# A change to a kernel

A Trainium2 kernel in raw Bass. Each change is traced through the code before it is run; then its result is given, and at the end why.

## The inputs

From the reference program:

~~~python
D_MODEL = 1024
BATCH = 1
SEQ = 256
DEPTH = 1
N_FOX_HEADS = 8
FOX_HEAD_DIM = 64
FOX_WIDTH = N_FOX_HEADS * FOX_HEAD_DIM
N_DIFF_HEADS = 4
DIFF_QK_DIM = 64
DIFF_V_DIM = 2 * DIFF_QK_DIM
DIFF_QK_WIDTH = N_DIFF_HEADS * 2 * DIFF_QK_DIM
DIFF_WIDTH = N_DIFF_HEADS * DIFF_V_DIM
MIX_WIDTH = FOX_WIDTH + DIFF_WIDTH
IN_SIZES = (FOX_WIDTH, FOX_WIDTH, FOX_WIDTH, N_FOX_HEADS,
            DIFF_QK_WIDTH, DIFF_QK_WIDTH, DIFF_WIDTH)
IN_WIDTH = sum(IN_SIZES)
IN_SPLITS = tuple(int(v) for v in np.cumsum(IN_SIZES)[:-1])
ROPE_THETA = 500000.0
ROPE_DIM = DIFF_QK_DIM // 4
D_FF = 2816
FFN_RESIDUAL_WEIGHT = 0.5
Q_BLOCK = 128
RMS_EPS = 1e-6
HG_HEADS = 8
HG_DK = 128
HG_DV = 128
HG_WIDTH = HG_HEADS * HG_DK
HG_CHUNK = 64
AT_HEADS = 8
AT_DH = 128
AT_WIDTH = AT_HEADS * AT_DH
MOBA_BLOCK = 256
MOBA_TOPK = 3
Q_CHUNK = 16
REL_BUCKETS = 32
REL_MAX_DIST = 128
D_FF_2 = -(-8 * D_MODEL // (3 * 256)) * 256
N_BRANCH = 2
NORM_EPS = 1e-6
IN_COLS = sum(IN_SIZES_2)
def setup_inputs(seed=0):
    out = dict(first_inputs(seed))
    for name, value in second_inputs(seed + 1).items():
        if name != "x":
            out[name + "_2"] = value
    return out
def setup_inputs(seed=0):
    import zlib
    import numpy as np
    out = dict(_drawn_inputs(seed))
    spreads = {}
    factors = {'ffn1_post_g': 3.858,
     'mix_post_g': 3.547,
     'fox_forget_b': 8.0,
     'diff_lambda_q1': 8.0,
     'diff_subln_g': 4.626,
     'ffn2_pre_g': 5.476,
     'ffn2_post_g': 7.928,
     'attn_norm_g_2': 5.625,
     'hg_out_norm_g_2': 8.0,
     'q_norm_g_2': 8.0,
     'k_norm_g_2': 8.0,
     'rel_bias_table_2': 5.003,
     'ffn_norm_g_2': 5.363}
    for name, (base, spread) in spreads.items():
        noise = np.random.default_rng([zlib.crc32(name.encode()), seed]).standard_normal(out[name].shape)
        drawn = base * np.exp(spread * noise) if base else spread * noise
        out[name] = __import__('jax').numpy.asarray(drawn.astype(out[name].dtype))
    for name, factor in factors.items():
        out[name] = (out[name] * factor).astype(out[name].dtype)
    return out
~~~

## The kernel

This version passes the check below. Parts that the changes do not touch are left out, as marked.

~~~python
from contextlib import ExitStack
import numpy as np
import concourse.bass as bass
from concourse import mybir
F32 = mybir.dt.float32
F32R = mybir.dt.float32r
BF16 = mybir.dt.bfloat16
U8 = mybir.dt.uint8
ALU = mybir.AluOpType
ACT = mybir.ActivationFunctionType
AX = mybir.AxisListType.X
P = 128
S = 256
TT = S // P
D = 1024
KT = D // P
D_FF = 2816
FC = 256
NC = D_FF // FC
BLK = 512
RING = 3
PIECE = 2048
# ... lines 23 to 25 left out
REL_BUCKETS, REL_MAX_DIST = 32, 128
# ... lines 27 to 31 left out
TOEP = 384
AUG = 64 + 2
FQ, FK, FV, DQ, DK, DV, MIX = (512 * n for n in range(7))
# ... lines 35 to 48 left out
T_FFN1, T_WIN, T_WOUT, T_FFN2, T_WIN2, T_WHG, T_WAT, T_WOUT2, T_FFN3 = range(9)
# ... lines 50 to 52 left out
FILLS = [DIFF_FIRST if u == T_WOUT else BY_HALF if u in (T_FFN1, T_WOUT2) else BY_TILE for u in range(9)]
C_ID, C_TRI, C_ONES, C_MASK, C_COS, C_SIN, C_SAME = 0, 128, 256, 384, 512, 528, 544
C_END = 608
# ... lines 56 to 71 left out
G_TURN, G_QG, G_KG, G_GAM, G_END = 0, 72, 73, 74, 90
def constants():
    c = np.zeros((P, C_END), np.float32)
    row, col = np.arange(P)[:, None], np.arange(P)[None, :]
    c[:, C_ID:C_ID + P] = row == col
    c[:, C_TRI:C_TRI + P] = row <= col
    c[:, C_ONES:C_ONES + P] = 1.0
    c[:, C_MASK:C_MASK + P] = np.where(col > row, MASKED, 0.0)
    inv = np.float32(ROPE_THETA) ** (-np.arange(0, 16, 2, dtype=np.float32) / np.float32(16))
    ang = np.arange(S, dtype=np.float32)[:, None] * inv[None, :].astype(np.float32)
    for t in range(TT):
        c[:, C_COS + 8 * t:C_COS + 8 * t + 8] = np.cos(ang[t * P:(t + 1) * P])
        c[:, C_SIN + 8 * t:C_SIN + 8 * t + 8] = np.sin(ang[t * P:(t + 1) * P])
    c[:, C_SAME:C_SAME + HALF] = row % HALF == np.arange(HALF)[None, :]
    lv = np.zeros((P, N_RADIX, QN), np.float32)
    for r, m in enumerate(RADIX):
        for i, (at, n) in enumerate(((QX, 3 * m), (QY, 2 * m), (QZ, m))):
            of_block = (np.arange(n * HALF // (4 * m)) // n)[None, :]
            lv[:, r, at:at + of_block.size] = (row % HALF // (4 * m) == of_block) & (row // m % 4 == i)
    dist = 255 - np.arange(S)
    exact = REL_BUCKETS // 2
    nf = np.maximum(dist, 1).astype(np.float32)
    large = exact + (np.log(nf / exact) / np.log(REL_MAX_DIST / exact) * (REL_BUCKETS - exact)).astype(np.int32)
    bucket = np.where(dist < exact, dist, np.minimum(large, REL_BUCKETS - 1))
    hot = (np.arange(REL_BUCKETS)[:, None] == bucket[None, :]).astype(np.float32)
    return c, lv, hot
def per(ap, m):
# ... lines 99 to 105 stand in the diff
        def sem(name):
            return ctx.enter_context(nc.semaphore(name))
        level = sb("level", [P, N_RADIX, QN], U8)
        id16 = sb("id16", [P, P], BF16)
        mx = sb("mx", [P, 8])
        nmx = sb("nmx", [P, 8])
        x = sb("x", [P, TT, D])
        raw = sb("raw", [P, RING, PIECE])
        whi = sb("whi", [P, RING, PIECE], F32R)
        wlo = sb("wlo", [P, RING, PIECE], F32R)
        act_in = sb("act_in", [P, KT, 2, S], F32R)
        act_hi, act_lo = act_in[:, :, 0, :], act_in[:, :, 1, :]
        xs = sb("xs", [P, TT, D])
        tmp = sb("tmp", [P, 2, BLK])
        junk = sb("junk", [P, D], BF16)
        post = sb("post", [P, D])
        with nc.sbuf_tensor("proj_rounded", [P, TT, PROJ], F32R) as proj_rounded:
            pass
        proj = sb("proj", [P, TT, PROJ])
        with ExitStack() as ffn_part:
            sil, hid = (ffn_part.enter_context(nc.sbuf_tensor(n, [P, TT, FC], F32)) for n in ("sil", "hid"))
# ... lines 127 to 129 left out
        q_sb = sb("att_q", [P, 2, S])
        k_sb = sb("att_k", [P, 2, S])
        e_sb = sb("att_e", [P, 2, 3 * P])
        pT_sb = sb("att_pT", [P, 2, 3 * P])
        dec_sb = sb("att_dec", [P, 2, 3 * P])
        fixed = sb("fixed", [P, G_END + C_END])
# ... lines 136 to 147 stand in the diff
        lam = sb("lam", [P, 8])
        sums = sb("sums", [P, 62])
        post_ms = sb("post_ms", [P, TT])
        ms = sb("ms", [P, 32])
        rstd = sb("rstd", [P, 60])
        warm = sb("warm", [P, 5])
        den = sb("den", [P, 4])
        rden = sb("rden", [P, 12])
        acc = ctx.enter_context(nc.psum_tensor("acc", [P, TT, 2, BLK], F32))
        gu = ctx.enter_context(nc.psum_tensor("gu", [P, TT, BLK], F32))
        tp = ctx.enter_context(nc.psum_tensor("tp", [P, 2, BLK], F32))
        def block_banks(g):
            b = g - 6
            if b < 6:
                return [gu, acc[:, 0, :, :], acc[:, 1, :, :], acc[:, 0, :, :], tp, acc[:, 0, :, :]][g] if b < 0 else \
                    [gu, acc[:, 0, :, :], acc[:, 1, :, :]][b % 3]
            return [gu, tp][b % 2] if b < 14 else [acc[:, 0, :, :], tp][b % 2]
        def evac_n(g):
            return g + 1 - (4 if g > 7 else 0)
        def head_banks(n):
            return [acc[:, 1, :, :], gu, acc[:, 0, :, :], acc[:, 1, :, :], gu, acc[:, 0, :, :], acc[:, 1, :, :], tp][n]
        def head_places(tile, at, i):
            return tile[:, :, at + i * P:at + (i + 1) * P]
        FORMER = {3: 1, 5: 3, 14: 12, 15: 13, 16: 14, 17: 15, 18: 16, 19: 17, 21: 19, 22: 20, 23: 21}
        def right_of(ap, m):
            return ap.rearrange("p (b two m) -> p b two m", two=2, m=m)[:, :, 1, :]
# ... lines 174 to 180 stand in the diff
        raw_in = [sem(f"raw_in{s}") for s in range(RING)]
        hi_ready, lo_ready, piece_used = sem("hi_ready"), sem("lo_ready"), sem("piece_used")
        row_product, row_copied, row_padded = sem("row_product"), sem("row_copied"), sem("row_padded")
        row_out, rows_spread, bias_in, post_in = sem("row_out"), sem("rows_spread"), sem("bias_in"), sem("post_in")
        dve_setup, act_setup = sem("dve_setup"), sem("act_setup")
        src_ready, turn_full, turn_scaled = sem("src_ready"), sem("turn_full"), sem("turn_scaled")
        act_hi_ready, act_lo_ready = sem("act_hi_ready"), sem("act_lo_ready")
# ... lines 188 to 240 left out
        turned = acc[:, 1, :, :]
        def pair(p):
            return (1, 0, 2)[p // 4], p % 4
        def score_banks(p):
            return tp if p in (4, 6) else gu
# ... lines 246 to 249 left out
        def late_half(p, h):
            return gu[:, h, 0:S] if pair(p)[0] == 1 else late(p)[:, h * S:(h + 1) * S]
        def early_half(p, h):
            return gu[:, h, S:S + P] if pair(p)[0] == 1 else early(p)[:, h * P:(h + 1) * P]
        def late_both(p):
            return gu[:, :, 0:S] if pair(p)[0] == 1 else heads(late(p), 2)
        def early_both(p):
            return gu[:, :, S:S + P] if pair(p)[0] == 1 else heads(early(p), 2)
        def o_place(p, h, t):
            if pair(p)[0] == 0:
                return score_banks(p)[:, 1, S + (2 * h + t) * 64:S + (2 * h + t + 1) * 64]
            if pair(p)[0] == 1:
                return gu[:, 1 - t, 0:P]
            return gu[:, 0, (2 * h + t) * P:(2 * h + t + 1) * P]
        def wout_banks(b):
            return (acc[:, 0, :, :], tp)[b]
        def total(m, t, b):
            return wout_banks(b)[:, t, :] if m == 1 else acc[:, t, b, :]
# ... lines 268 to 292 left out
        def fill_bank(u, i):
            if u == T_WOUT:
                return (gu if i < 2 else acc[:, 1, :, :])[:, i % 2, :]
            return {T_FFN2: acc[:, 1, :, :], T_WHG: acc[:, 1, :, :], T_WOUT2: gu}.get(u, tp)[:, i % 2, :]
# ... lines 297 to 303 stand in the diff
        def first_gain(i, a):
            at = G_TURN + 4 * FILLS[T_FFN1][i][1] + a
            return cols[:, at:at + 1]
        def scaled_n(f):
# ... lines 308 to 312 left out
        X_TURNS = [T_FFN1, T_WIN, T_FFN2, T_WIN2, T_FFN3]
        def last_hT(h, t):
            return h[:, 2 * t:2 * t + 2, P:2 * P]
        gate, row = tmp[:, 0, :].rearrange("p (a n) -> p a n", a=2), tmp[:, 1, 0:S]
        turned_rstd, turned_hid = acc[:, 1, 0, 0:S], acc[:, 1, 1, :].rearrange("p (a n) -> p a n", a=2)
# ... lines 318 to 328 left out
        for name in ("pre0", "post0", "pre1", "diff", "post1", "pre2", "post2", "pre3", "moba_q", "moba_k", "hg",
# ... lines 330 to 332 left out
            elif name in ("moba_q", "moba_k"):
# ... lines 334 to 378 left out
        def _(sp):
            def load(k, r, parts):
                if k >= RING:
                    sp.wait_ge(lo_ready, k - RING + 1 + 3 * r)
                for dst, src in parts:
                    sp.dma_start(dst, src).then_inc(raw_in[k % RING], 16)
            def gate_up(f, k, r, c, j):
                dst = raw[:, k % RING, :].rearrange("p (k n) -> p k n", k=4)
                load(k, r, [(dst[:, :, w * FC:(w + 1) * FC],
                             m.rearrange("(k p) n -> p k n", p=P)[:, 4 * j:4 * j + 4, bass.ds(c * FC, FC)])
                            for w, m in enumerate((wg_d[f], wu_d[f]))])
            def gate_or_up(w, k, r, c):
                dst = raw[:, k % RING, :].rearrange("p (k n) -> p k n", k=KT)
                load(k, r, [(dst[:, 4 * a:4 * a + 4, :],
                             w.rearrange("(k p) n -> p k n", p=P)[:, 4 * a:4 * a + 4, bass.ds(c * FC, FC)])
                            for a in range(2)])
            def down(f, k, r, c):
                dst = raw[:, k % RING, :].rearrange("p (k n) -> p k n", k=2)
                load(k, r, [(dst[:, w, :], wd_d[f][bass.ds(c * FC + w * P, P), :]) for w in range(2)])
            def x_part(t, h):
                sp.dma_start(x[:, t, h * BLK:(h + 1) * BLK], x_d[t * P:(t + 1) * P, h * BLK:(h + 1) * BLK])\
                  .then_inc(x_in[2 * t + h], 16)
            def half_piece(j, a):
                dst = raw[:, j, :].rearrange("p (k n) -> p k n", k=4)
# ... lines 403 to 413 stand in the diff
                x_part(1, 1)
                half_piece(1, 1)
            def ffn(f, n0):
                if f == 0:
# ... lines 418 to 421 left out
                gate_or_up(wg_d[f], n0 + 2, 0, 1)
                if f == 0:
                    sp.dma_start(fixed[:, G_END + P:], fixed_d[:, G_END + P:]).then_inc(fixed_in, 16)
                gate_or_up(wu_d[f], n0 + 3, 0, 1)
                down(f, n0 + 4, 0, 0)
                with sp.Fori(2, NC - 1) as c:
                    gate_or_up(wg_d[f], n0 + 5, c - 2, c)
                    down(f, n0 + 6, c - 2, c - 1)
                    gate_or_up(wu_d[f], n0 + 7, c - 2, c)
# ... lines 431 to 435 left out
            def wide(w, k, r, col, j):
                dst = raw[:, k % RING, :].rearrange("p (k n) -> p k n", k=4)
                src = w.rearrange("(k p) n -> p k n", p=P)
                load(k, r, [(dst[:, 2 * a:2 * a + 2, :], src[:, 4 * j + 2 * a:4 * j + 2 * a + 2, bass.ds(col, BLK)])
# ... lines 440 to 447 left out
            def post_gain(m):
                if m:
                    sp.wait_ge(x_half, 2 * TT * m)
                else:
                    sp.wait_ge(dve_setup, 1)
                sp.dma_start(post[:, :], post_d[m:m + 1, :].to_broadcast([P, D])).then_inc(post_in, 16)
# ... lines 454 to 466 left out
            for n in range(HG_PIECES):
                gate_or_up(win2_d, N_WIN2 + 4 + n, 0, (HF if n < 4 else HQ) // FC + n % 4)
            with sp.Fori(2, 6) as i:
# ... lines 470 to 474 left out
            for t in range(TT):
                for b in range(2):
                    for c in range(2 if t and b else 1):
                        sp.wait_ge(x_half, bank_n(4, t, b) + c)
                        at = slice(b * BLK + c * S, b * BLK + (c + 1) * S) if t and b else slice(b * BLK, (b + 1) * BLK)
                        sp.dma_start(out_d[t * P:(t + 1) * P, at], x[:, t, at]).then_inc(out_in, 16)
            sp.wait_ge(out_in, 16 * (2 * TT + 1))
        @block.tensor
        def _(pe):
# ... lines 484 to 518 left out
            def turn_by_rows(banks, a, src):
                for n in range(2):
                    at = slice(64 * n, 64 * n + 64)
                    mm = pe.transpose(banks[:, n, 64 * a:64 * a + 64], src[at, :], idn[at, at])
                return mm
            def fill(u, i, src):
# ... lines 525 to 528 left out
                for a in range(4):
                    mm = pe.transpose(fill_bank(u, i)[:, a * P:(a + 1) * P], src(t, 4 * h + a), idn)
                mm.then_inc(turn_full, 1)
            def fills(u, src, *which):
                for i in which:
                    fill(u, i, src)
# ... lines 535 to 541 left out
            def warm_up(n):
                for _ in range(n):
                    pe.matmul(gu[:, 1, :], junk[:, 0:P], junk[:, 0:BLK], start=True, stop=True)
            def first_block():
                u = T_FFN1
                def turn(i):
                    t, h = FILLS[u][i]
                    pe.wait_ge(x_in[2 * t + h], 16)
# ... lines 550 to 560 stand in the diff
                    pe.matmul(gu[:, t, :], hi, w_hi, start=j == 0 and a == 0, stop=False)
                    pe.matmul(gu[:, t, :], lo, w_hi, start=False, stop=False)
                    if rests is not None:
                        pe.wait_ge(*rests)
                    return pe.matmul(gu[:, t, :], hi, w_lo, start=False, stop=j == 1 and a == 3)
                pe.wait_ge(warm_ready, 1)
                warm_up(7)
# ... lines 568 to 584 stand in the diff
                pe.wait_ge(part_hi, 3)
                product(0, 0, 2, rests=(part_lo, 3))
                pe.wait_ge(hi_ready, 1)
# ... lines 588 to 593 stand in the diff
                pe.wait_ge(part_hi, 4)
                product(1, 0, 0, rests=(part_lo, 4))
                product(1, 0, 1)
                pe.wait_ge(hi_ready, 2)
                product(1, 0, 2, rests=(lo_ready, 2))
# ... lines 599 to 623 left out
            def ffn(f, n0, u_next):
# ... lines 625 to 631 left out
                def turn_last(t):
                    pe.wait_ge(h_ready, h0 + 2 * NC - 1 + t)
                    for a in range(2):
                        mm = pe.transpose(gu[:, t, a * P:(a + 1) * P], hid[:, t, a * P:(a + 1) * P], idn)
# ... lines 636 to 655 left out
                def down(k, r, hT, first, t, ends=False):
# ... lines 657 to 659 left out
                    for a in range(2):
                        for b in range(2):
                            mm = three(acc[:, t, b, :], *hT(a, t), w_hi[:, a, b * BLK:(b + 1) * BLK],
# ... lines 663 to 666 left out
                def last_down(k, t):
# ... lines 668 to 670 left out
                    for b in range(2):
                        if t and b and u_next is None:
                            for c in range(2):
                                at = slice(b * BLK + c * S, b * BLK + (c + 1) * S)
                                for a in range(2):
                                    mm = three(gu[:, c, 0:S], *of_last(a, t), w_hi[:, a, at], w_lo[:, a, at],
# ... lines 677 to 679 left out
                        for a in range(2):
                            mm = three(acc[:, t, b, :], *of_last(a, t), w_hi[:, a, b * BLK:(b + 1) * BLK],
# ... lines 682 to 709 left out
                half(k + 1, 0, tp, 1, 0).then_inc(gu_first, 1)
# ... lines 711 to 988 left out
            pe.matmul(tp[:, 1, P:S], f[1], tri, start=False, stop=True).then_inc(decay_sum, 1)
# ... lines 990 to 1077 left out
            for b in range(2):
                half(N_WOUT2 + 2 + b, 0, acc[:, :, b, :], 1, 0, T_WOUT2).then_inc(acc_bank, 1)
# ... lines 1080 to 1088 left out
        def _(act):
            def hi(k, r=0):
# ... lines 1091 to 1095 left out
                act.activation(split_weights(k)[0], raw[:, k % RING, :], ACT.Copy).then_inc(hi_ready, 1)
            def fills(u, *which):
                if u in TURN_AFTER:
                    act.wait_ge(piece_used, TURN_AFTER[u])
                for i in which:
                    f = turn_n(u) + i
                    act.wait_ge(turn_scaled, scaled_n(f))
                    act.activation(turned_place(u, *FILLS[u][i])[0], heads(tmp[:, f % 2, :], 4), ACT.Copy)\
                       .then_inc(act_hi_ready, 1)
# ... lines 1105 to 1138 left out
            def ffn(f, n0, n1):
                h0, s0, t0 = 2 * f * NC, 2 * f * (NC - 2), f * (2 * NC - 1)
                def edge_silu(k, c, t):
# ... lines 1142 to 1147 left out
                    act.activation(sil[:, t, :], (tp if c else gu)[:, t, 0:FC], ACT.Silu, scale=rstd[:, t:t + 1])                       .then_inc(sil_ready, 1)
# ... lines 1149 to 1152 left out
                def hidden(c, a):
                    act.wait_ge(h_ready, h0 + 2 * c + 1 + a)
                    act.activation(hT_hi[:, a, :], hid[:, a, :], ACT.Copy).then_inc(hT_hi_ready, 1)
# ... lines 1156 to 1166 left out
                act.activation(row, turned_rstd, ACT.Copy).then_inc(rstd_row, 1)
                act.wait_ge(hT_full, 3 * f + 1)
                act.activation(hT_hi[:, :, :], turned_hid, ACT.Copy).then_inc(hT_hi_ready, 1)
# ... lines 1170 to 1191 left out
                for t in range(TT):
# ... lines 1193 to 1195 left out
                    act.activation(last_hT(act_hi, t), heads(gu[:, t, 0:S], 2), ACT.Copy).then_inc(hT_hi_ready, 1)
            def evac(g, used, dst):
                act.wait_ge(piece_used, used)
                src = block_banks(g)[:, 0, :]
# ... lines 1200 to 1212 left out
            def q_out(p):
                kind, i = pair(p)
                act.wait_ge(qkT_full, p + 1)
                if kind == 1:
                    act.activation(q_sb[:, 0, :], turned[:, 0, 0:S], ACT.Copy, scale=FOX_SCALE).then_inc(qT_ready, 1)
# ... lines 1218 to 1224 left out
            def exps(p):
# ... lines 1226 to 1229 left out
                src = logits(p)
# ... lines 1231 to 1247 left out
            def weights_out(p):
# ... lines 1249 to 1252 left out
                act.activation(pT_sb[:, 0, 0:n], turned[:, 0, 0:n], ACT.Copy).then_inc(pT_a, 1)
            def diff_and_fox():
                def first_out(p):
# ... lines 1256 to 1258 left out
                    act.activation(proj[:, 0, MIX + BLK + p * P:MIX + BLK + (p + 1) * P], o_place(p, 0, 0), ACT.Copy,
                                   scale=rden[:, n + 2:n + 3]).then_inc(o_first, 1)
                def squares(i):
                    act.wait_ge(o_out, i + 1)
                    act.wait_ge(o_first, i + 1)
                    for t in range(TT):
                        src = proj[:, t, MIX + BLK + i * P:MIX + BLK + (i + 1) * P]
                        n = 2 * i + t
                        ins = act.activation(junk[:, n * P:(n + 1) * P], src, ACT.Square, accum_out=sums[:, 2 + n:3 + n])
# ... lines 1268 to 1311 left out
            def rounded_out(p):
                act.wait_ge(pv_done, p + 1)
                act.activation(attn_hi(p - 8), heads(gu[:, 0, :], 2), ACT.Copy).then_inc(attn_hi_ready, 1)
# ... lines 1315 to 1337 left out
                    for h in here[2]:
                        after(n0, g0, h)
                return here[1]
            def load_table(n, function):
# ... lines 1342 to 1364 stand in the diff
                act.dma_start(row_d, proj[0:8, 0, 0:TOEP]).then_inc(row_out, 16)
# ... lines 1366 to 1383 stand in the diff
            first_hi(1, 2, 2)
            fills(T_FFN1, 3)
            hi(2)
            ffn(0, N_FFN1, N_WIN)
            act.wait_ge(row_out, 16)
            act.dma_start(skew_d.rearrange("(p h n) -> p h n", p=P, h=8),
                          row_d.rearrange("(o h) n -> o h n", o=1).to_broadcast([P, 8, TOEP])).then_inc(rows_spread, 16)
# ... lines 1391 to 1419 left out
            act.activation(head_row, tp[:, 0, 0:S], ACT.Copy).then_inc(rstd_row, 1)
# ... lines 1421 to 1439 left out
            def spread(r, t):
# ... lines 1441 to 1445 left out
                for i, at in ((1, QY), (0, QX), (2, QZ)):
                    n = (3 - i) * m
                    place = hg_queries(t)[:, :, at:at + n * HALF // (4 * m)].rearrange("p h (b n) -> p h b n", n=n)
                    ins = act.activation(place[:, :, :, 0:m], q[:, :, :, (i + 1) * m:(i + 2) * m], ACT.Copy)
# ... lines 1450 to 1465 left out
            def unpack(t):
                act.wait_ge(hg_copied, product_n(N_RADIX - 1, t))
                for a in range(2):
                    at = slice(a * HALF, (a + 1) * HALF)
                    ins = act.activation(attnT[at, 2 * t, :, at], heads(packed(t)[at, :], 8), ACT.Copy)
# ... lines 1471 to 1473 left out
            for t in range(TT):
                act.activation(attnT[0:HALF, 2 * t, :, HALF:P], heads(acc[t * HALF:(t + 1) * HALF, 0, 0, :], 8), ACT.Copy)\
# ... lines 1476 to 1485 left out
            act.activation(attnT[:, 1, :, :], heads(acc[:, 0, :, :].rearrange("p b n -> p (b n)"), 8), ACT.Copy)\
# ... lines 1487 to 1491 left out
            for t in range(TT):
                act.wait_ge(hg_o, t + 1)
                act.wait_ge(head_sums, head_n("moba_k", t))
                act.activation(xs[:, t, :], acc[:, t, :, :].rearrange("p b n -> p (b n)"), ACT.Square)\
# ... lines 1496 to 1528 left out
        def _(pool):
# ... lines 1530 to 1554 left out
            def ffn(f):
                h0, s0 = 2 * f * NC, 2 * f * (NC - 2)
                pool.wait_ge(rstd_row, rstd_rows(f))
                with pool.Fori(1, NC - 1) as c:
                    for a in range(2):
                        pool.wait_ge(gate_sum, s0 + 2 * c - 1 + a)
                        pool.tensor_tensor(gate[:, a, :], gate[:, a, :], row, ALU.mult).then_inc(gate_scaled, 1)
                        pool.wait_ge(sil_ready, h0 + 2 * c + 1 + a)
                        pool.tensor_tensor(sil[:, a, :], sil[:, a, :], row, ALU.mult).then_inc(sil_scaled, 1)
            def odd_heads(a, one):
# ... lines 1565 to 1571 stand in the diff
            pool.dma_start(rows[:, :], rows_d.to_broadcast([P, R_END])).then_inc(tail_in, 16)
            pool.dma_start(post[:, 0:N_RADIX * QN], level_d).then_inc(tail_in, 16)
            norm("pre0")
            odd_heads(fox_q, -1.0)
            odd_heads(fox_k, 1.0)
# ... lines 1577 to 1595 left out
            pool.dma_start(bass.AP(tensor=row_d.tensor, offset=0, ap=[[S, 8], [1, S]]), decay_rows).then_inc(aug_out, 16)
            pool.wait_ge(aug_out, 16)
            for a, r in ((fox_q, 0), (fox_k, 1)):
                for h, at in ((0, 64), (1, 0)):
                    pool.dma_start(a[h][at + r:at + r + 1, :, :], bass.AP(tensor=row_d.tensor, offset=h * S, ap=[[8 * S, 1], [2 * S, 4], [1, S]]))                        .then_inc(aug_in, 16)
# ... lines 1601 to 1634 left out
            for t in range(TT):
                pool.dma_start(heads(proj[:, t, HI:HI + D], 8),
                             bass.AP(tensor=skew_d.tensor, offset=P - 1 + t * P,
# ... lines 1638 to 1642 left out
        def _(dve):
# ... lines 1644 to 1648 left out
            def lo(k, r=0):
                dve.wait_ge(hi_ready, k + 1 + 3 * r)
                w_hi, w_lo = split_weights(k)
                dve.tensor_tensor(w_lo, raw[:, k % RING, :], w_hi.bitcast(F32), ALU.subtract).then_inc(lo_ready, 1)
            def half_lo(k, b):
                dve.wait_ge(hi_ready, k + 1)
                w_hi, w_lo = (w[:, b * PIECE // 2:(b + 1) * PIECE // 2] for w in split_weights(k))
                ins = dve.tensor_tensor(w_lo, raw[:, k % RING, b * PIECE // 2:(b + 1) * PIECE // 2], w_hi.bitcast(F32),
# ... lines 1657 to 1659 left out
            def fill_scaled(u, i):
                f = turn_n(u) + i
                dve.wait_ge(turn_full, f + 1)
# ... lines 1663 to 1667 left out
            def fill_rest(u, i):
                f = turn_n(u) + i
                dve.wait_ge(act_hi_ready, f + 1)
                hi, rest = turned_place(u, *FILLS[u][i])
                dve.tensor_tensor(rest, heads(tmp[:, f % 2, :], 4), hi.bitcast(F32), ALU.subtract)\
                   .then_inc(act_lo_ready, 1)
# ... lines 1674 to 1704 left out
            def residual(j, t, b):
                await_bank(dve, j, t, b)
                dve.tensor_tensor(columns(x, t, b), columns(x, t, b), acc[:, t, b, :], ALU.add).then_inc(x_half, 1)
# ... lines 1708 to 1732 left out
            def ffn(f, n0, n1):
# ... lines 1734 to 1742 left out
                def gate_parts(k, r, c, a):
# ... lines 1744 to 1747 left out
                    dve.tensor_reduce(gate[:, a, :], tp[:, a, :].rearrange("p (two n) -> p n two", two=2), AX, ALU.add)                       .then_inc(gate_sum, 1)
                def up_parts(k, r, c, a):
# ... lines 1750 to 1753 left out
                    dve.tensor_reduce(hid[:, a, :], gu[:, a, :].rearrange("p (two n) -> p n two", two=2), AX, ALU.add)                       .then_inc(up_sum, 1)
# ... lines 1755 to 1796 left out
            def evac(g, used, dst):
                dve.wait_ge(piece_used, used)
                src = block_banks(g)[:, 1, :]
# ... lines 1800 to 1828 left out
            def maxima(p, late_found=False):
                dve.wait_ge(scores_done, p + 1)
                lt, el = late_both(p), early_both(p)
                if p >= 8:
                    if p >= 10:
                        dve.wait_ge(exp_done, p - 1)
                    i, dst = p - 8, logits(p)
# ... lines 1836 to 1916 left out
            def diff_and_fox():
# ... lines 1918 to 1966 left out
                fill_rest(T_WOUT, 0)
# ... lines 1968 to 1972 left out
                fill_rest(T_WOUT, 1)
# ... lines 1974 to 2020 left out
            def first_lo(j, a, n):
# ... lines 2022 to 2024 left out
                else:
                    dve.wait_ge(part_hi, a + 1 if j == 0 else 4)
                w_hi, w_lo = split_weights(j)
                dve.tensor_tensor(w_lo[:, cut], raw[:, j, cut], w_hi[:, cut].bitcast(F32), ALU.subtract)\
# ... lines 2029 to 2038 stand in the diff
                    ins.then_inc(act_lo_ready if a == 3 else tile_lo, 1)
            def first_setup():
                dve.wait_ge(tail_in, 16 * 3)
                dve.wait_ge(fixed_in, 16)
# ... lines 2043 to 2045 left out
                dve.wait_ge(act_setup, 1)
                dve.tensor_tensor(fgw_split[:, :, 1, :], fgw[:, :, :], fgw_split[:, :, 0, :].bitcast(F32), ALU.subtract)\
                   .then_inc(dve_setup, 1)
                g = cols[:, G_TURN + 8 * T_WOUT + 4:G_TURN + 8 * T_WOUT + 8]
                link(dve.tensor_scalar(g, g, 1.0 - LAM_INIT, None, ALU.mult))
# ... lines 2051 to 2066 stand in the diff
            lo(2)
            ffn(0, N_FFN1, N_WIN)
            norms_between(0, T_WIN, N_WIN)
            dve.wait_ge(rstd_ready, norm_n("pre1", 1))
            dve.wait_ge(row_out, 16)
# ... lines 2072 to 2074 left out
            dve.tensor_copy(tmp[0:16, 1, 0:S], tp[0:16, 0, 0:S]).then_inc(gate_copied, 1)
# ... lines 2076 to 2087 left out
            for t in range(TT):
                ins = dve.scalar_tensor_tensor(out=lf[:, 2, t, :], in0=tp[:, 0, P * t + 8:P * t + 16],
                                               scalar=rstd[:, t:t + 1], in1=rows[:, R_FB:R_FB + 8], op0=ALU.mult, op1=ALU.add)
            link(ins)
            for t in range(TT):
                ins = dve.scalar_tensor_tensor(out=lf[:, 1, t, :], in0=tp[:, 0, P * t:P * t + 8],
# ... lines 2094 to 2108 left out
            for h in range(4, 11):
                after(N_WIN, 0, h)
                if h == 9:
                    dve.wait_ge(decay_sum, 1)
                    dve.tensor_copy(decay_rows, tp[0:8, 1, 0:S]).then_inc(aug_ready, 1)
# ... lines 2114 to 2125 left out
            def summed(i):
# ... lines 2127 to 2133 left out
                elif i >= 10:
# ... lines 2135 to 2297 left out
            def merge_hg(b):
                dve.wait_ge(piece_used, N_WHG + 2 + 2 * b)
                dve.wait_ge(merge_gates, TT)
                for t in range(TT):
                    total, gate = (proj[:, t, col + b * BLK:col + (b + 1) * BLK] for col in (HI, G0))
                    dve.tensor_tensor(total, acc[:, t, b, :], gate, ALU.mult).then_inc(merged, 1)
            def merge_at(b):
# ... lines 2305 to 2307 left out
                link(dve.tensor_tensor(gate, (gu, tp)[b][:, :, :], gate, ALU.mult))
# ... lines 2309 to 2331 left out
            link(dve.tensor_tensor(last, last, acc[:, 1, 1, :], ALU.add))
            residual(4, 1, 0)
            dve.wait_ge(last_part, 1)
            dve.tensor_tensor(last[:, 0:S], last[:, 0:S], gu[:, 0, 0:S], ALU.add).then_inc(x_half, 1)
            dve.wait_ge(piece_used, N_END)
            dve.tensor_tensor(last[:, S:BLK], last[:, S:BLK], gu[:, 1, 0:S], ALU.add).then_inc(x_half, 1)
def kernel(**inputs):
    import concourse.bacc as bacc
    from concourse.bass_utils import run_bass_kernel_spmd
    def of(name, *shape):
        return np.ascontiguousarray(np.asarray(inputs[name]).reshape(shape))
    const, lv, hot_np = constants()
    one = np.ones((P, 8), np.float32)
    def by_feature(name):
        return of(name, KT, P).T
    def of_head(name, times):
        return np.repeat(of(name, P, 1), times, axis=1)
    packed_cols = np.concatenate([
# ... lines 2350 to 2352 left out
        by_feature("ffn_norm_g_2"), of("q_norm_g_2", P, 1), of("k_norm_g_2", P, 1),
        of("hg_lb_gamma_2", 2, KT, P).transpose(2, 0, 1).reshape(P, 16)], axis=1)
    packed_rows = np.concatenate([
        of(n, 1, 64) for n in ("diff_lambda_q1", "diff_lambda_k1", "diff_lambda_q2", "diff_lambda_k2")
    ] + [of("fox_forget_b", 1, 8)], axis=1)
    arrays = {"x": of("x", S, D)}
    for f, names in enumerate((("ffn1_w_gate", "ffn1_w_up", "ffn1_w_down"),
                               ("ffn2_w_gate", "ffn2_w_up", "ffn2_w_down"),
                               ("w_ffn_gate_2", "w_ffn_up_2", "w_ffn_down_2"))):
        for what, name in zip(("gate", "up"), names):
            arrays[f"{what}{f}"] = of(name, D, D_FF)
        arrays[f"down{f}"] = of(names[2], D_FF, D)
    arrays["w_in"] = of("w_in", D, 3080)
    arrays["w_out"] = of("w_out", D, D)
    arrays["w_in_2"] = of("w_in_2", D, PROJ)
    for name in ("w_branch_hg_2", "w_branch_attn_2", "w_out_2"):
        arrays[name] = of(name, D, D)
# ... lines 2370 to 2378 stand in the diff
    skew = nc.dram_tensor("skew", (P * 8 * TOEP,), F32, kind="Internal").ap()
# ... lines 2380 to 2386 stand in the diff
~~~

## The check

Each version is built for the chip and then run in the instruction-level simulator with its race detector on. The run must end, and the outputs must be finite and agree with the reference within bounds. A version can fail by a data race, a semaphore race, a deadlock, NaN or inf, wrong values, a read of memory that it has not written, or a refusal by the build. The simulator fills memory that was never written with NaN and refuses most reads of bytes that still belong to an earlier tile.

## Change 1, to the kernel above

~~~diff
--- before.py
+++ after.py
@@ -99,7 +99,7 @@
     n = ap.shape[1]
     return ap.rearrange("p (k o) -> p k o", o=1).to_broadcast([ap.shape[0], n, m])
 def build(nc, x_d, wg_d, wu_d, wd_d, win_d, wout_d, win2_d, whg_d, wat_d, wout2_d,
-          fixed_d, rows_d, post_d, rel_d, level_d, hot_d, out_d, row_d, skew_d):
+          fixed_d, rows_d, post_d, bias_parts_d, level_d, out_d, row_d, skew_d):
     with ExitStack() as ctx:
         def sb(name, shape, dt=F32):
             return ctx.enter_context(nc.sbuf_tensor(name, shape, dt))
@@ -136,12 +136,12 @@
         idn, cols, rest = fixed[:, 0:P], fixed[:, P:P + G_END], fixed[:, P + G_END:P + G_END + C_END - P]
         tri, ones, mask = (rest[:, C - P:C] for C in (C_TRI, C_ONES, C_MASK))
         same = rest[:, C_SAME - P:C_SAME - P + HALF]
-        hot = sb("hot", [REL_BUCKETS, S])
+        bias_parts = sb("bias_parts", [REL_BUCKETS, S + 8])
+        hot, rel = bias_parts[:, 0:S], bias_parts[:, S:S + 8]
         mask16 = sb("mask16", [P, P], BF16)
         fgw = sb("fgw", [P, KT, 8])
         fgw_split = sb("fgw_split", [P, KT, 2, 8], F32R)
         rows = sb("rows", [P, R_END])
-        rel = sb("rel", [REL_BUCKETS, 8])
         mhalf = sb("mhalf", [P, 32])
         lf = sb("lf", [P, 9, TT, 8])
         lb = sb("lb", [P, 8, 8])
@@ -174,7 +174,7 @@
         def heads(ap, n):
             return ap.rearrange("p (h n) -> p h n", h=n)
         x_in = [sem(f"x_in{i}") for i in range(2 * TT)]
-        part_in = [sem(f"part_in{i}") for i in range(4)]
+        part_in = [sem(f"part_in{i}") for i in range(5)]
         tile_turned, tile_hi, tile_lo = sem("tile_turned"), sem("tile_hi"), sem("tile_lo")
         part_hi, part_lo, warm_ready, fixed_in = sem("part_hi"), sem("part_lo"), sem("warm_ready"), sem("fixed_in")
         head_in, bias_parts_in, tail_in = sem("head_in"), sem("bias_parts_in"), sem("tail_in")
@@ -297,7 +297,9 @@
         def rows_joined(banks):
             return banks.rearrange("p two (a m) -> p a two m", m=64)
         def first_bank(i, a):
-            return tp[:, a // 2, a % 2 * P:(a % 2 + 1) * P] if i else acc[:, a // 2, a % 2, 0:P]
+            if i:
+                return (tp[:, 0, 0:P], acc[:, 0, 0, 0:P], acc[:, 0, 1, 0:P], acc[:, 0, 0, P:2 * P])[a]
+            return acc[:, a // 2, a % 2, 0:P]
         def first_place(i, a):
             t, h = FILLS[T_FFN1][i]
             return [x[:, 4 * h + a, t * P:(t + 1) * P] for x in (act_hi, act_lo)]
@@ -403,11 +405,14 @@
                 for w, m in enumerate((wg_d[0], wu_d[0])):
                     sp.dma_start(dst[:, 2 * a:2 * a + 2, w * FC:(w + 1) * FC],
                                  m.rearrange("(k p) n -> p k n", p=P)[:, 4 * j + 2 * a:4 * j + 2 * a + 2, 0:FC])\
-                      .then_inc(part_in[2 * j + a], 16)
+                      .then_inc(part_in[2 * j + a + 1], 16)
+            def first_gate(a):
+                sp.dma_start(raw[:, 0, a * BLK:a * BLK + FC], wg_d[0][a * P:(a + 1) * P, 0:FC]).then_inc(part_in[a], 16)
             def first_pieces():
                 x_part(0, 0)
-                half_piece(0, 0)
+                first_gate(0)
                 x_part(1, 0)
+                first_gate(1)
                 half_piece(0, 1)
                 x_part(0, 1)
                 half_piece(1, 0)
@@ -550,11 +555,14 @@
                     if i >= 2:
                         fill(u, i, from_x)
                         return
-                    for a in range(4):
+                    for a in ((0, 1, 3, 2) if i else range(4)):
+                        if i and a == 2:
+                            pe.wait_ge(tile_lo, 2)
                         mm = pe.transpose(first_bank(i, a), from_x(t, 4 * h + a), idn)
-                        if a < 3 and (i == 0 or a == 1):
+                        if a == (2 if i else 3):
+                            mm.then_inc(turn_full, 1)
+                        elif not i or a != 1:
                             mm.then_inc(tile_turned, 1)
-                    mm.then_inc(turn_full, 1)
                 def product(j, t, a, rests=None):
                     w_hi, w_lo = (w.rearrange("p (k n) -> p k n", k=4)[:, a, :] for w in split_weights(j))
                     hi, lo = (place[:, a, :] for place in turned_place(u, t, j))
@@ -568,17 +576,16 @@
                 pe.wait_ge(head_in, 16)
                 turn(0)
                 warm_up(3)
-                pe.wait_ge(bias_parts_in, 16 * 2)
-                pe.matmul(gu[0:8, 1, 0:S], rel[:, :], hot[:, :], start=True, stop=True).then_inc(row_product, 1)
+                pe.wait_ge(bias_parts_in, 16)
+                pe.matmul(tp[0:8, 1, 0:S], rel, hot, start=True, stop=True).then_inc(row_product, 1)
                 for a in range(2):
                     pe.wait_ge(tile_lo, 1 + a)
                     pe.wait_ge(part_hi, 1 + a)
                     product(0, 0, a, rests=(part_lo, 1 + a))
                     if a == 0:
                         turn(1)
-                pe.wait_ge(row_copied, 1)
                 for a in range(2):
-                    pe.wait_ge(tile_lo, 4 + a)
+                    pe.wait_ge(tile_lo, 3 + a)
                     product(0, 1, a)
                 turn(2)
                 filled(u, 1)
@@ -588,6 +595,7 @@
                 product(0, 0, 3, rests=(lo_ready, 1))
                 filled(u, 2)
                 product(0, 1, 2)
+                pe.wait_ge(row_copied, 1)
                 turn(3)
                 product(0, 1, 3).then_inc(piece_used, 1)
                 filled(u, 3)
@@ -1342,23 +1350,22 @@
                 act.activation(warm[:, n:n + 1], mhalf[:, 0:1], function)
             def first_hi(j, a, n):
                 cut = slice(a * BLK, (a + n) * BLK)
-                act.wait_ge(part_in[2 * j + a // 2], 32)
+                act.wait_ge(part_in[a if j == 0 and a < 2 else 2 * j + a // 2 + 1], 32)
                 act.activation(split_weights(j)[0][:, cut], raw[:, j, cut], ACT.Copy)\
                    .then_inc(hi_ready if a + n == 4 else part_hi, 1)
             def first_turned(i, *tiles):
                 for a in tiles:
-                    if a == 3 or i and a == 2:
+                    if a == (2 if i else 3):
                         act.wait_ge(turn_full, i + 1)
                     else:
-                        act.wait_ge(tile_turned, 4 if i else a + 1)
+                        act.wait_ge(tile_turned, (5 if a else 4) if i else a + 1)
+                    if i and a == 3:
+                        act.wait_ge(tile_lo, 4)
                     ins = act.activation(first_place(i, a)[0], first_bank(i, a), ACT.Copy, scale=first_gain(i, a))
-                    if a == 3:
-                        ins.then_inc(act_hi_ready, 1)
-                    elif i == 0 or a == 1:
-                        ins.then_inc(tile_hi, 1)
+                    ins.then_inc(act_hi_ready if a == 3 else tile_hi, 1)
             def row_from_bank():
                 act.wait_ge(row_product, 1)
-                act.activation(proj[0:8, 0, 0:S], gu[0:8, 1, 0:S], ACT.Copy).then_inc(row_copied, 1)
+                act.activation(proj[0:8, 0, 0:S], tp[0:8, 1, 0:S], ACT.Copy).then_inc(row_copied, 1)
             def first_setup():
                 act.wait_ge(row_copied, 1)
                 act.wait_ge(row_padded, 1)
@@ -1366,18 +1373,22 @@
                 act.wait_ge(tail_in, 16 * 3)
                 act.activation(fgw_split[:, :, 0, :], fgw[:, :, :], ACT.Copy).then_inc(act_setup, 1)
             act.dma_start(fixed[:, 0:G_END + P], fixed_d[:, 0:G_END + P]).then_inc(head_in, 16)
-            for dst, src in ((hot[:, :], hot_d), (rel[:, :], rel_d)):
-                act.dma_start(dst, src).then_inc(bias_parts_in, 16)
+            act.dma_start(bias_parts[:, :], bias_parts_d).then_inc(bias_parts_in, 16)
+            for a in range(2):
+                act.dma_start(raw[:, 0, a * BLK + FC:(a + 1) * BLK], wu_d[0][a * P:(a + 1) * P, 0:FC]).then_inc(part_in[a], 16)
             act.wait_ge(pool_step, 1)
             load_table(0, ACT.Silu)
-            first_turned(0, 0, 1, 2)
+            first_turned(0, 0)
             first_hi(0, 0, 1)
+            first_turned(0, 1)
+            first_hi(0, 1, 1)
+            first_turned(0, 2)
+            first_turned(1, 0, 1)
             first_turned(0, 3)
-            first_hi(0, 1, 1)
-            row_from_bank()
-            first_turned(1, 0, 1, 2, 3)
+            first_turned(1, 2, 3)
             first_hi(0, 2, 1)
             first_hi(0, 3, 1)
+            row_from_bank()
             first_hi(1, 0, 2)
             fills(T_FFN1, 2)
             x_sums(0, 0)
@@ -1565,7 +1576,7 @@
                 link(pool.memset(a[1][0:64, :, :], 0.0))
                 link(pool.memset(a[1][0:2, :, :], one))
             link(pool.memset(mhalf[:, :], -0.5))
-            pool.wait_ge(part_in[3], 32)
+            pool.wait_ge(part_in[4], 32)
             with nc.allow_non_contiguous_dma(reason="eight columns"):
                 pool.dma_start(fgw[:, :, :], win_d.rearrange("(k p) n -> p k n", p=P)[:, :, FOX_GATE:FOX_GATE + 8])\
                     .then_inc(tail_in, 16)
@@ -2029,10 +2040,10 @@
                    .then_inc(lo_ready if a + n == 4 else part_lo, 1)
             def first_rest(i, *tiles):
                 for a in tiles:
-                    if a == 3 or i and a == 2:
+                    if a == 3:
                         dve.wait_ge(act_hi_ready, i + 1)
                     else:
-                        dve.wait_ge(tile_hi, 4 if i else a + 1)
+                        dve.wait_ge(tile_hi, 3 * i + a + 1)
                     hi, rest = first_place(i, a)
                     ins = dve.scalar_tensor_tensor(out=rest, in0=first_bank(i, a), scalar=first_gain(i, a),
                                                    in1=hi.bitcast(F32), op0=ALU.mult, op1=ALU.subtract)
@@ -2051,16 +2062,18 @@
             dve.memset(junk[:, 0:BLK], 0.0).then_inc(warm_ready, 1)
             dve.memset(lf[:, 5:9, :, :], 0.0)
             dve.memset(proj[0:8, 0, S:TOEP], MASKED).then_inc(row_padded, 1)
-            first_rest(0, 0, 1, 2)
+            first_rest(0, 0)
             first_lo(0, 0, 1)
-            first_rest(0, 3)
+            first_rest(0, 1)
             first_lo(0, 1, 1)
-            first_rest(1, 0, 1, 2, 3)
+            first_rest(1, 0, 1)
+            first_rest(0, 2, 3)
+            first_rest(1, 2, 3)
             first_lo(0, 2, 1)
             first_lo(0, 3, 1)
             fill_scaled(T_FFN1, 2)
+            fill_rest(T_FFN1, 2)
             first_lo(1, 0, 2)
-            fill_rest(T_FFN1, 2)
             fill_scaled(T_FFN1, 3)
             first_lo(1, 2, 2)
             fill_rest(T_FFN1, 3)
@@ -2370,9 +2383,8 @@
     arrays["fixed"] = np.concatenate([const[:, 0:P], packed_cols, const[:, P:]], axis=1)
     arrays["packed_rows"] = np.ascontiguousarray(packed_rows)
     arrays["post_gains"] = np.concatenate([of(n, 1, D) for n in ("ffn1_post_g", "mix_post_g", "ffn2_post_g")], axis=0)
-    arrays["rel_table"] = of("rel_bias_table_2", REL_BUCKETS, 8)
+    arrays["bias_parts"] = np.concatenate([hot_np, of("rel_bias_table_2", REL_BUCKETS, 8)], axis=1)
     arrays["level_masks"] = lv.reshape(P, -1)
-    arrays["one_hot"] = hot_np
     nc = bacc.Bacc("TRN2", target_bir_lowering=False, num_devices=1)
     d = {n: nc.dram_tensor("in_" + n, a.shape, mybir.dt.from_np(a.dtype), kind="ExternalInput").ap() for n, a in arrays.items()}
     out = nc.dram_tensor("out", (S, D), F32, kind="ExternalOutput").ap()
@@ -2380,7 +2392,7 @@
     row = nc.dram_tensor("bias_rows", (8, TOEP), F32, kind="Internal").ap()
     build(nc, d["x"], [d[f"gate{f}"] for f in range(3)], [d[f"up{f}"] for f in range(3)],
           [d[f"down{f}"] for f in range(3)], d["w_in"], d["w_out"], d["w_in_2"], d["w_branch_hg_2"],
-          d["w_branch_attn_2"], d["w_out_2"], d["fixed"], d["packed_rows"], d["post_gains"], d["rel_table"],
-          d["level_masks"], d["one_hot"], out, row, skew)
+          d["w_branch_attn_2"], d["w_out_2"], d["fixed"], d["packed_rows"], d["post_gains"], d["bias_parts"],
+          d["level_masks"], out, row, skew)
     r = run_bass_kernel_spmd(nc, [{"in_" + n: a for n, a in arrays.items()}], core_ids=[0])
     return r.results[0]["out"].reshape(1, S, D)
~~~

### Trace

1. The diff, hunk by hunk.
- `build` signature: `rel_d` and `hot_d` become `bias_parts_d`.
- SBUF: `hot` and `rel` become views of `bias_parts` [32, 264].
- `part_in` grows from 4 to 5 semaphores.
- `first_bank(1, a)` becomes tp0, acc00 columns 0:128, acc01 columns 0:128, acc00 columns 128:256 (acc00 is `acc[:, 0, 0, :]`).
- SP: `half_piece` increments `part_in[2j+a+1]`. `first_gate(0)` and `first_gate(1)` replace `half_piece(0, 0)`.
- PE `turn(1)` takes order 0, 1, 3, 2, with a `tile_lo` wait and new increments.
- PE: the row product moves from gu1 to tp1, the `tile_lo` waits become 3 and 4, and `row_copied` is awaited before `turn(3)`.
- ACT: new indices, waits, order and DMAs. Pool waits on `part_in[4]`.
- DVE: new `tile_hi` waits and order.
- Host: one concatenated array and a new argument list.

2. Host and bias operands. `hot_np` is [32, 256] float32 and the table is [32, 8], so axis 1 gives [32, 264]. The views `0:S` and `S:S + 8` match that order. The call passes post_gains, bias_parts, level_masks, out, row, skew, the order of the signature. SBUF bytes are 264·4 = 1056 against 1024 + 32 before. The matmul `tp[0:8, 1, 0:S], rel, hot` has K=32, M=8, N=256 and stays in one bank. Both operands start at partition 0. One DMA gives 16, and the wait is 16.

3. First weights. Does the split load fill the same bytes? The old view has k=4, n=512, with gate at 0:256 and up at 256:512. `first_gate(a)` writes raw slot 0 columns a·512 to a·512+256 from rows a·128. ACT writes a·512+256 to (a+1)·512 from the up matrix, same rows. Each adds 16 to `part_in[a]`, so the wait for 32 is met only by both in full. That is the safe form for two DMAs sharing a semaphore, since the Trainium skill's DMA page says an intermediate count does not tell which bytes landed.
The others: `half_piece(0,1)` goes to index 2, (1,0) to 3, (1,1) to 4, 32 each. `first_hi` asks index 0 and 1 for a=0 and 1, 2 for (0,2) and (0,3), 3 for (1,0) and 4 for (1,2). Pool's old `part_in[3]` was (1,1), now 4. All agree.

4. PE increments. `turn(0)`: a=0, 1, 2 take `tile_turned` to 1, 2, 3; a=3 gives `turn_full` 1. `turn(1)`: a=0 gives `tile_turned` 4, a=1 nothing, a=3 gives 5, a=2 gives `turn_full` 2. ACT asks 4 for (1,0), 5 for (1,1) and (1,3), `turn_full` 2 for (1,2). The (1,1) transpose precedes the one that gives 5. TensorE matmuls complete in program order by the skill's TensorE page, so 5 covers it.

5. ACT to DVE counts. ACT order (0,0), (0,1), (0,2), (1,0), (1,1), (0,3), (1,2), (1,3) gives `tile_hi` 1, 2, 3, 4, 5, then `act_hi_ready` 1, `tile_hi` 6, `act_hi_ready` 2. DVE's `3 * i + a + 1` asks 1, 2, 3 for i=0 and 4, 5, 6 for i=1; a=3 asks `act_hi_ready` i+1. Each matches its own tile.

6. DVE counts. Order (0,0), (0,1), (1,0), (1,1), (0,2), (0,3), (1,2), (1,3) gives `tile_lo` 1, 2, 3, 4, 5, then `act_lo_ready` 1, `tile_lo` 6, `act_lo_ready` 2. PE waits 1 and 2 for `product(0,0,a)`, 3 and 4 for `product(0,1,a)`: the right tiles. Does `product(0, 0, 2)` still find tile (0,2)? It now comes after (1,1), so 4 would not cover it. `filled(u, 1)` stands before it; its body is left out, but the name and the use fit `act_lo_ready` 1, which DVE's queue raises after (0,2) and (0,3).

7. Reuse of acc00 by `turn(1)`. The old tile (0,0) was read by ACT, then by DVE, whose completion makes `tile_lo` 1. PE has waited `tile_lo` 1 in the loop's a=0 trip before `turn(1)`. Could PE write (1,3) while ACT reads (1,1), both in acc00? `(5 if a else 4)` holds ACT's (1,1) until (1,3) has been written. The transposes write disjoint columns and overwrite rather than accumulate, so clearing bits costs nothing.

8. Two readers of acc00. ACT reads (1,3) while DVE may read (1,1), and the skill's PSUM page makes even two reads of one bank and quadrant a collision. `act.wait_ge(tile_lo, 4)` makes DVE's read of (1,1) finish first. DVE's (1,3) waits `act_hi_ready` 2. ACT's next PSUM read is of tp, not acc00.

9. acc01: (0,1) is released by `pe.wait_ge(tile_lo, 2)` before the transpose of (1,2). ACT reads after `turn_full` 2, DVE after `tile_hi` 6. While PE writes acc01, the others can be on acc00, acc10, acc11 or tp0, all other banks.

10. tp. The row product writes tp1 before `turn(1)` writes tp0. `turn(2)` overwrites tp0 after `tile_lo` 4, past (1,0)'s reads at 3. ACT's row copy reads tp1; the next writer of tp1 is `turn(3)`, whose `fill_bank` is `tp[:, 1, :]`, and `pe.wait_ge(row_copied, 1)` is directly before it. DVE's `fill_scaled` of fill 2 reads tp0 only. In gu1, `product(0, 1, 0)` follows only PE's own warm-up writes, so the moved wait is no longer needed there.

11. Can this block? PE reaches (1,2) and waits `tile_lo` 2. DVE needs `tile_hi` 2 and, before it, `first_lo(0, 0, 1)` with `part_hi` 1. ACT gives `part_hi` 1 then `tile_hi` 2 with only `tile_turned` 2 and `part_in[0]` behind them, all already possible. ACT's (1,0) needs `turn(1)`, which follows `product(0,0,0)`: `part_lo` 1, given by the same `first_lo`. ACT's (1,3) needs `tile_lo` 4, DVE's (1,1), needing `tile_hi` 5 and `part_hi` 2, both given earlier.

12. The later part. `part_lo` is 1, 2, 3 for piece 0, `lo_ready` 1 for (0,3), `part_lo` 4 for (1,0,2). DVE now runs `fill_rest` of fill 2 before `first_lo(1, 0, 2)`. It waits `act_hi_ready` 3 from ACT's `fills(T_FFN1, 2)`, which has row_from_bank and `first_hi(1, 0, 2)` before it. `row_product` is early, `part_in[3]` is DMA, and `turn_scaled` comes from DVE's previous instruction. Nothing there needs `part_lo` 4. PE's `row_copied` wait before `turn(3)` depends on ACT's copy, which precedes fill 2. `fill_scaled` of fill 3 then runs, and no cycle forms.

13. Weighing. Every changed count and every reused bank has a closing wait. The riskiest access is ACT's read of tile (1,3) in acc00 beside DVE's read of (1,1), closed by `act.wait_ge(tile_lo, 4)`. The remaining uncertainty is in left-out lines such as `filled` and `fill`. The forecast is a pass.

Verdict before the run: it passes the check (chance of passing: 90 in 100).

### Result

The version passed the check. It also gave the right result on a Trainium2 chip.

## Why change 1 passed

A near version failed with a data race:

~~~text
PsumBankConflict: PSUM bank conflict (core 0): PE WRITE(tp) and the earlier Activation READ(tp) both use PSUM bank 6, partitions 0-31, and nothing orders them: the earlier instruction is Activation instruction #15 and engine PE is only synchronized with Activation instructions through #12.
Prior Instruction I-4212 : ACT Activation wait:S[tile_lo]>=3 out=[dt.float32r@act_in_set+1664:[[4096, 128], [1, 128]]] in=[dt.float32@tp_set+128:[[1024, 128], [1, 128]], 0, dt.float32@fixed_set+131:[[698, 128], [1, 1]], 0] func=ActivationFunctionType.Copy  update:S[act_hi_ready]++1
[cut]
~~~

From that version to this one:

~~~diff
--- before.py
+++ after.py
@@ -298,7 +298,7 @@
             return banks.rearrange("p two (a m) -> p a two m", m=64)
         def first_bank(i, a):
-            if i and a in (0, 3):
-                return tp[:, 0, a // 3 * P:(a // 3 + 1) * P]
-            return acc[:, 0, a - 1, 0:P] if i else acc[:, a // 2, a % 2, 0:P]
+            if i:
+                return (tp[:, 0, 0:P], acc[:, 0, 0, 0:P], acc[:, 0, 1, 0:P], acc[:, 0, 0, P:2 * P])[a]
+            return acc[:, a // 2, a % 2, 0:P]
         def first_place(i, a):
             t, h = FILLS[T_FFN1][i]
@@ -556,5 +556,5 @@
                         fill(u, i, from_x)
                         return
-                    for a in ((0, 3, 1, 2) if i else range(4)):
+                    for a in ((0, 1, 3, 2) if i else range(4)):
                         if i and a == 2:
                             pe.wait_ge(tile_lo, 2)
@@ -562,5 +562,5 @@
                         if a == (2 if i else 3):
                             mm.then_inc(turn_full, 1)
-                        elif not i or a:
+                        elif not i or a != 1:
                             mm.then_inc(tile_turned, 1)
                 def product(j, t, a, rests=None):
@@ -1359,7 +1359,7 @@
                         act.wait_ge(turn_full, i + 1)
                     else:
-                        act.wait_ge(tile_turned, (4, 5, 5, 4)[a] if i else a + 1)
+                        act.wait_ge(tile_turned, (5 if a else 4) if i else a + 1)
                     if i and a == 3:
-                        act.wait_ge(tile_lo, 3)
+                        act.wait_ge(tile_lo, 4)
                     ins = act.activation(first_place(i, a)[0], first_bank(i, a), ACT.Copy, scale=first_gain(i, a))
                     ins.then_inc(act_hi_ready if a == 3 else tile_hi, 1)
~~~

The easiest place to break is tp bank 0 when `turn(2)` rewrites it. Before it, PE has waited only up to `tile_lo` 4, just before `product(0, 1, 1)`; `filled(u, 1)` comes after it. DVE raises 4 on tile (1,1), having waited `tile_hi` 5, so PE knows of ACT's reads only up to (1,1).

Here `first_bank` leaves just (1,0) in tp bank 0. Its reads end by `tile_lo` 3, and (1,3) moves to `acc[:, 0, 0, P:2 * P]`. In acc00 the new neighbour is (1,1), and `act.wait_ge(tile_lo, 4)` keeps ACT's read of (1,3) behind DVE's read of (1,1).

The near version put (1,3) in `tp[:, 0, ...]` columns 128:256. The message shows that read: `in=tp_set+128`, wait `tile_lo>=3`, update `act_hi_ready`. ACT's order is (1,1), (0,3), (1,2), (1,3). If (1,3) is #15, then (1,1) is #12, exactly where the message says PE's knowledge ends. The part of the message that is kept does not name the PE write. Bank 6 is tp bank 0, and in the printed code the next PE write there is `turn(2)`, whose `fill_bank` is `tp[:, 0, :]`.

The rule, from the message and the Trainium skill's PSUM page, is that two engines on one bank and quadrant need an ordering, whatever the columns. The chip result covers only this version; none is given for the near version.

The trace in hindsight. The forecast was right. Step 10 decided it: "turn(2) overwrites tp0 after tile_lo 4, past (1,0)'s reads at 3", which holds only because (1,3) has left tp. Step 8 correctly closed the new sharing of acc00.
Step 11 is false in "with only tile_turned 2 and part_in[0] behind them": ACT also passes `act.wait_ge(pool_step, 1)` first, whose increment is in left-out lines. The run ended, so that wait is met.
Step 13 says "every reused bank has a closing wait", yet no step examined the next PE write to acc00 after (1,3). The pass settles that doubt for the checker.
Steps 6, 10, 12 and 13 rested on bodies left out in whole or in part, of `filled`, `fill_scaled` and `fill`.

To carry over. When transposed tiles are moved between PSUM banks, list for each bank its last readers on both engines, and check that the wait before the bank's next PE write covers the latest one, not just the tile whose count it names. Disjoint columns do not excuse a missing order.
